# A change to a kernel

A Trainium2 kernel in raw Bass. Each change is traced through the code before it is run; then its result is given, and at the end why.

## The inputs

From the reference program:

~~~python
D_MODEL = 1024
BATCH = 1
SEQ = 256
DEPTH = 1
DILATED_PATTERNS = ((128, 1), (512, 4), (2048, 16))
N_GROUPS = len(DILATED_PATTERNS)
HEADS_PER_GROUP = 4
N_HEADS_A = N_GROUPS * HEADS_PER_GROUP
HEAD_DIM = 128
QKV_WIDTH = N_HEADS_A * HEAD_DIM
ATTN_OUT = HEADS_PER_GROUP * HEAD_DIM
CONV_DIM = D_MODEL
CONV_WIDTH = 31
D_FF = 2816
FFN_CONV_WIDTH = 3
N_BUCKETS = 32
MAX_DISTANCE = 2048
IN_WIDTH = 3 * QKV_WIDTH + 2 * CONV_DIM + 2 * D_MODEL
RMS_EPS = 1e-6
LN_EPS = 1e-5
NEG_INF = -1e30
CHUNK = 64
Q_BLOCK = 128
D_A = D_MODEL // 2
N_A = 64
H_A = D_A // N_A
LORA_W = max(32, int(round(1.8 * D_A ** 0.5 / 32)) * 32)
LORA_A = max(32, int(round(1.8 * D_A ** 0.5 / 32)) * 32)
LORA_G = max(32, int(round(0.6 * D_A ** 0.8 / 32)) * 32)
LNX_EPS = 64e-5
D_B = D_MODEL // 2
HD_B = 64
H_B = D_B // HD_B
D_FF_2 = ((8 * D_MODEL // 3 + 255) // 256) * 256
SHIFT_COLS = 3 * D_A + LORA_W + LORA_A + LORA_G
FOX_COLS = 3 * D_B + H_B
_drawn_inputs = setup_inputs
def setup_inputs(seed=0):
    out = dict(first_inputs(seed))
    for name, value in second_inputs(seed + 1).items():
        if name != "x":
            out[name + "_2"] = value
    return out
def setup_inputs(seed=0):
    import zlib
    import numpy as np
    out = dict(_drawn_inputs(seed))
    spreads = {}
    factors = {'b_gate': 7.942,
     'conv_ln_b': 3.286,
     'ffn_conv_b': 3.199,
     'ffn1_norm_2': 4.361,
     'mix_norm_2': 3.067,
     'rwkv_w_up_2': 8.0,
     'rwkv_a0_2': 8.0,
     'rwkv_k_k_2': 53.776,
     'rwkv_k_a_2': 6.026,
     'rwkv_lnx_g_2': 33.593,
     'rwkv_lnx_b_2': 64.0,
     'fox_f_bias_2': 2.793,
     'fox_q_norm_2': 8.0,
     'fox_k_norm_2': 8.0,
     'ffn2_norm_2': 4.808}
    for name, (base, spread) in spreads.items():
        noise = np.random.default_rng([zlib.crc32(name.encode()), seed]).standard_normal(out[name].shape)
        drawn = base * np.exp(spread * noise) if base else spread * noise
        out[name] = __import__('jax').numpy.asarray(drawn.astype(out[name].dtype))
    for name, factor in factors.items():
        out[name] = (out[name] * factor).astype(out[name].dtype)
    return out
~~~

## The kernel

This version passes the check below. Parts that the changes do not touch are left out, as marked.

~~~python
import math
from contextlib import ExitStack
import numpy as np
import concourse.bass as bass
from concourse import mybir
F32 = mybir.dt.float32
F32R = mybir.dt.float32r
ALU = mybir.AluOpType
ACT = mybir.ActivationFunctionType
AX = mybir.AxisListType
P = 128
T = 256
# ... lines 13 to 28 left out
NEG = -1e30
HALF = 512
HT = HALF // P
HD = 64
# ... lines 33 to 38 stand in the diff
GATES_2 = FOX + NH
RING = 3
CW = 2048
def bucket_runs():
# ... lines 43 to 62 left out
    def value(self, name):
        return self.count.get(name, 0)
    def one(self, name):
        self.count[name] = self.count.get(name, 0) + 1
        return 1
def block_pair(nc, inp, out, scratch, shifted):
    ctx = ExitStack()
    with ctx:
        S = Signals(nc, ctx)
        def sb(name, shape, dt=F32):
            return ctx.enter_context(nc.sbuf_tensor(name, shape, dt))
        bank = [ctx.enter_context(nc.psum_tensor(f"bank{b}", [P, 512], F32)) for b in range(8)]
        raw = [sb(f"w_raw{s}", [P, CW]) for s in range(RING)]
        w_hi = [sb(f"w_hi{s}", [P, CW], F32R) for s in range(RING)]
        w_lo = [sb(f"w_lo{s}", [P, CW], F32R) for s in range(RING)]
        X_hi, X_lo = sb("X_hi", [P, NT, T], F32R), sb("X_lo", [P, NT, T], F32R)
        Y_hi, Y_lo = sb("Y_hi", [P, NT, T], F32R), sb("Y_lo", [P, NT, T], F32R)
        x = sb("x", [P, TT, D])
        sq = sb("sq", [P, 4, 512])
        ident, ones, head_ones = sb("ident", [P, P]), sb("ones", [P, P]), sb("head_ones", [P, P])
        par = sb("par", [P, 5 * P])
        eps = sb("eps", [P, 4])
        stat = sb("stat", [P, 18])
        rcol, rstd, diag = sb("rcol", [P, 4]), sb("rstd", [P, T]), sb("diag", [P, TT, P])
        ARENA = 18700
        arena = sb("arena", [P, ARENA])
        def region(at, *shape):
            n = int(np.prod(shape))
            assert at + n <= ARENA
            v = arena[:, at:at + n]
            if len(shape) == 2:
                v = v.rearrange("p (a b) -> p a b", a=shape[0])
            if len(shape) == 3:
                v = v.rearrange("p (a b c) -> p a b c", a=shape[0], b=shape[1])
            return v
        def flat(v):
            return v.rearrange("p a b -> p (a b)")
        def pairs(b):
            return bank[b][:, :].rearrange("p (m t) -> p m t", m=2)
        def over(v, n):
            return v[:, None, :].to_broadcast([P, n, v.shape[1]])
# ... lines 104 to 107 left out
        at = 0
# ... lines 109 to 115 left out
        at = 0
# ... lines 117 to 128 left out
        for h in range(2):
            stage("fox_q_norm_2", 1, at + 1, inp["fox_q_norm_2"], HD * h)
# ... lines 131 to 133 left out
        at = 2 * P
        for name in ("ffn_conv_w", "conv_dw_w"):
            v = inp[name].rearrange("a k (r c) -> (a k r) c", c=P)
            first, done = at, 0
            while done < v.shape[0]:
                n = min(P - at % P, v.shape[0] - done)
                stage(name, at // P, at % P, v[done:done + n, :])
                at, done = at + n, done + n
# ... lines 142 to 269 left out
        ar = region(0, NCH * HT, 2 * CHUNK)
# ... lines 271 to 275 left out
        unshifted = region(14336, 4, T + 1)
        lora_in = region(15364, 2, T + 1)
        lora_act = region(15878, 2, T)
        lora_w = region(16390, 2, HALF)
# ... lines 280 to 289 stand in the diff
        fv = region(8192, TT, HALF)
        late_sq = region(5120, HT, T)
        gate_2a, gate_2b = region(6144, NT, T), region(9216, NT, T)
# ... lines 293 to 300 stand in the diff
        head_pick, head_spread = sb("head_pick", [P, 38]), sb("head_spread", [P, HT, P])
        head_rows = diag[0:64, 0, :]
        bank_of, reads, times = {}, {}, [0] * 3
        for n in [*range(A_PA), *range(B0, B_RP)]:
# ... lines 305 to 316 left out
            return bank[(early, late)[f // 4][f % 2]][:, c:c + T]
        def weighed(it):
            return bank[5 if it == UNITS - 2 else 7][:, 256:384]
        def all_read(before):
# ... lines 321 to 326 stand in the diff
        rden = small[:, 4:6]
        forget_col = small[:, 8:24].rearrange("p (t h) -> p t h", t=TT)
        dec_end = small[:, 24:40].rearrange("p (t c) -> p t c", t=HT)
        kept, q_gain = small[:, 56:60], small[:, 60:61]
        def second_constants(told, pool, g):
            g.memset(mask_2[:], 1.0).then_inc(S["pool_step"], told.one("pool_step"))
            g.memset(levels[:], 0.0).then_inc(S["pool_step"], told.one("pool_step"))
# ... lines 334 to 336 left out
            g.memset(resets[:, 0:T:CHUNK], 0.0).then_inc(S["pool_step"], told.one("pool_step"))
# ... lines 338 to 343 left out
            g.tensor_copy(head_pick[:, 6:8], head_ones[:, 0:P:HD]).then_inc(S["pool_step"], told.one("pool_step"))
            spread = head_spread[:, :, :].rearrange("p a (h d) -> p a h d", h=2)
            for q in range(2):
                g.affine_select(out=spread, in_=spread, compare_op=ALU.not_equal, fill=1.0, base=-32 * q,
                                pattern=[[-2, HT], [-1, 2], [0, HD]], channel_multiplier=1).then_inc(
                    S["pool_step"], told.one("pool_step"))
# ... lines 350 to 376 stand in the diff
                    pool.wait_ge(S[done], told.value(done))
        def by_chunk(v):
            return v.rearrange("p t (c s) -> p t c s", c=NCH)
        def ar_part(k):
# ... lines 381 to 386 stand in the diff
                    pe.wait_ge(S[f"bank{bank_of[n]}_read"], reads[n] - 1)
                if tokens:
                    by_tokens(n, n % RING, bank_of[n], steps=steps)
                else:
                    by_columns(n, n % RING, bank_of[n], fresh=fresh, midway=midway, steps=steps)
            def to_tokens(src, c, t, h, o):
                return pe.matmul(o, head(src, h, t, slice(c * CHUNK, (c + 1) * CHUNK)),
                                 head(ident, h, slice(HD * h, HD * (h + 1))), start=True, stop=True)
            def all_to_tokens(src, b):
                for c in range(NCH):
                    for t in range(HT):
                        u = c * HT + t
                        for h in range(2):
                            mm = to_tokens(src, c, t, h, head(bank[b + u // 8], h, slice(u % 8 * CHUNK, u % 8 * CHUNK + CHUNK)))
# ... lines 401 to 436 left out
            pe.wait_ge(S["masks_ready"], 1)
# ... lines 438 to 446 left out
            for tt in range(TT):
                mm = pe.matmul(bank[3][:, 256 + tt * NH:256 + (tt + 1) * NH], forget[32:32 + NH, tt * P:(tt + 1) * P],
                               ident[32:32 + NH, 32:32 + NH], start=True, stop=True)
# ... lines 450 to 460 left out
            for c in range(NCH):
                if c == 1:
                    pe.wait_ge(S["bonus_read"], 2)
                for k, (src, b) in enumerate(((b_dec, 4 + 2 * (c % 2)), (k_dec, 5 + 2 * (c % 2)))):
                    if c > 1:
                        pe.wait_ge(S["masked"], 2 * (c - 2) + k + 1)
                    for t in range(HT):
                        for h in range(2):
                            mm = pe.matmul(head(bank[b], h, slice(t * P, (t + 1) * P)),
                                           head(src, h, t, slice(c * CHUNK, (c + 1) * CHUNK)),
                                           head(ar, h, c * HT + t), start=True, stop=True)
                    mm.then_inc(S["chunk_scores"], told.one("chunk_scores"))
            pe.wait_ge(S["masked"], 2 * NCH - 2)
            all_to_tokens(b_dec, 4).then_inc(S["units_turned"], told.one("units_turned"))
            pe.wait_ge(S["masked"], 2 * NCH)
            all_to_tokens(k_dec, 6).then_inc(S["units_turned"], told.one("units_turned"))
            pe.wait_ge(S["turned_copied"], 2)
            all_to_tokens(v_s, 4).then_inc(S["units_turned"], told.one("units_turned"))
            columns(B_FOX + 3, steps=(0, 1))
# ... lines 480 to 513 stand in the diff
                if n > 1:
# ... lines 515 to 523 stand in the diff
                if n == 1:
                    columns(B_FOX + 3, steps=(4, 5))
                else:
                    second_product(n - 1, 1)
                if n == LEVELS:
# ... lines 529 to 533 left out
                elif n < LEVELS:
# ... lines 535 to 537 left out
            second_product(LEVELS, 1)
            columns(B_GA, steps=(0, 1))
            for c in range(NCH):
# ... lines 541 to 545 left out
                def cell(b, t, h):
                    return head(bank[b], h, slice(t * CHUNK, (t + 1) * CHUNK))
                def mul(o, left, right, start, stop):
                    return pe.matmul(o, left, right, start=start, stop=stop, skip_group_check=True)
                def decayed(k, u, h):
                    return head(ar, h, u, slice(k * CHUNK, (k + 1) * CHUNK))
                pe.wait_ge(S["xt_added"], 2 * LEVELS)
                if c > 0:
                    pe.wait_ge(S["w_copied"], c)
                mm = each(lambda t, h, u: mul(cell(4, t, h), head(m_k, h, u, slice(0, CHUNK)), head(v_tok, h, u),
                                              t == 0, not c and t == HT - 1))
                if c:
                    pe.wait_ge(S["state"], c)
                    mm = each(lambda t, h, u: mul(cell(4, t, h), decayed(0, u, h), head(state_t, h, t), False,
                                                  t == HT - 1))
                mm.then_inc(S["w_summed"], told.one("w_summed"))
                if c > 0:
                    pe.wait_ge(S["y_copied"], c)
                each(lambda t, h, u: mul(cell(7, t, h), head(v_tok, h, u), head(m_k, h, u, slice(CHUNK, P)),
                                         t == 0, False))
# ... lines 566 to 571 stand in the diff
                    S["sa_summed"], told.one("sa_summed"))
                if c < NCH - 1:
                    each(lambda t, h, u: mul(cell(6, t, h), head(k_tok, h, u), head(v_tok, h, u), t == 0, False))
                    pe.wait_ge(S["sa_copied"], c + 1)
                    each(lambda t, h, u: mul(cell(6, t, h), head(b_tok, h, u), head(sa_s, h, t), False,
                                             t == HT - 1)).then_inc(S["state_summed"], told.one("state_summed"))
                if c == NCH - 1:
                    columns(B_GA, steps=(1, 2))
                pe.wait_ge(S["sa_copied"], c + 1)
                each(lambda t, h, u: mul(cell(7, t, h), head(sa_s, h, t), head(m_b, h, u, slice(CHUNK, P)),
                                         False, t == HT - 1)).then_inc(S["y_summed"], told.one("y_summed"))
            columns(B_GA, steps=(2, 3))
            pe.wait_ge(S["y_copied"], NCH)
# ... lines 585 to 597 left out
            def f_scores(it):
# ... lines 599 to 605 left out
                for h in range(2):
                    mm = pe.matmul(bank[4 + h][:, 0:w], head(fq, h, t, slice(i * P, (i + 1) * P)),
                                   head(fk, h, t, slice(0, w)), start=True, stop=True)
# ... lines 609 to 619 left out
            for it in range(FUNITS):
# ... lines 621 to 636 left out
                for b in range(2 * (i + 1)):
                    mm = pe.transpose(bank[6][:, b * P:(b + 1) * P], fs_t[:, it % 2, b * P:(b + 1) * P], ident[:])
# ... lines 639 to 648 left out
                for h in range(2):
                    for kb in range(i + 1):
                        b = h * (i + 1) + kb
                        c = (2 * t + h) * HD
                        mm = pe.matmul(head(bank[7], h, slice(0, P)), fv[:, kb, c:c + HD],
# ... lines 654 to 665 left out
        def act_mixer(told, act, a, split, spread, state):
            def copies(ready, count, dst, b, name):
                act.wait_ge(S[ready], count)
                for f in range(2):
                    done = name
                    a.activation(flat(dst[:, 8 * f:8 * f + 8, :]), bank[b + f][:, :], ACT.Copy).then_inc(
                        S[done], told.one(done))
# ... lines 673 to 680 left out
            for ready, b, dst, gain, done in (("decay_in", 6, dec, "rwkv_w0_2", "decay_read"),
                                              ("rate_in", 4, rate, "rwkv_a0_2", "rate_read")):
                act.wait_ge(S[ready], 1)
                for t in range(HT):
                    a.activation(dst[:, t, :], bank[b + t // 2][:, t % 2 * T:t % 2 * T + T], ACT.Sigmoid,
                                 bias=col(gain, t)).then_inc(S[done], told.one(done))
# ... lines 687 to 697 left out
            for f in range(2):
                a.activation(flat(g_out[:, 2 * f:2 * f + 2, :]), bank[6 + f][:, :], ACT.Copy).then_inc(
# ... lines 700 to 712 left out
            a.activation(flat(dec_prev), flat(dec_prev), ACT.Exp, scale=-EXP_HALF).then_inc(
                S["decays"], told.one("decays"))
            a.activation(flat(dec), flat(dec_inv), ACT.Exp, scale=-EXP_HALF).then_inc(
                S["decays"], told.one("decays"))
            a.activation(flat(dec_inv), flat(dec_inv), ACT.Exp, scale=EXP_HALF).then_inc(
                S["decays"], told.one("decays"))
            for n in range(B_FOX + 1, B_FOX + 5):
                split(n)
# ... lines 721 to 727 stand in the diff
                v = [a.activation(fv[:, t, 256 * j:256 * j + 256], bank[bank_of[m]][:, t * T:t * T + T],
                                  ACT.Copy, scale=rcol[:, t:t + 1]) for t in range(TT)]
                v[1].then_inc(S[f"bank{bank_of[m]}_read"], 1)
            for n in range(1, LEVELS + 1):
                if n == 4:
# ... lines 733 to 739 stand in the diff
            v_tokens(1)
            for c in range(NCH):
                act.wait_ge(S["w_summed"], c + 1)
                a.activation(flat(w_s), bank[4][:, 0:T], ACT.Copy).then_inc(S["w_copied"], told.one("w_copied"))
                act.wait_ge(S["sa_summed"], c + 1)
                a.activation(flat(sa_s), bank[5][:, 0:T], ACT.Copy).then_inc(S["sa_copied"], told.one("sa_copied"))
                act.wait_ge(S["y_summed"], c + 1)
                a.activation(y_t[:, :, c * CHUNK:(c + 1) * CHUNK],
                             bank[7][:, 0:T].rearrange("p (t s) -> p t s", t=HT), ACT.Copy).then_inc(
                    S["y_copied"], told.one("y_copied"))
            for k, (src, e) in enumerate(((fq, 0), (fk, 0), (y_t, 2))):
# ... lines 751 to 756 left out
                a.activation(flat(late_sq), flat(src), ACT.Square).then_inc(S["late_squared"], told.one("late_squared"))
                act.wait_ge(S["head_sums"], k + 2)
                a.activation(head_rows, bank[3][0:64, 256:384], ACT.Sqrt, bias=eps[0:64, e:e + 1], scale=1.0 / HD).then_inc(
# ... lines 760 to 771 left out
            for it in range(FUNITS):
# ... lines 773 to 775 left out
                a.activation(fpT[:, 0:w], bank[6][:, 0:w], ACT.Copy).then_inc(S["fpT_ready"], told.one("fpT_ready"))
                act.wait_ge(S["f_pv_done"], it + 1)
                a.activation(Y_hi[:, HT + t, i * P:(i + 1) * P], bank[7][:, 0:P], ACT.Copy).then_inc(
# ... lines 779 to 785 left out
                if it == 3:
                    act.wait_ge(S["y_ready"], 1)
                    a.activation(Y_hi[:, 0:HT, :], y_t, ACT.Copy).then_inc(S["y_hi"], told.one("y_hi"))
            for n in range(B_FP, ffn_at[2]):
                if n >= B_WO:
                    split(n + 2)
                if n == B_FP:
                    for g, lo in ((gate_2a, 0), (gate_2b, 4)):
                        for m in range(B_GA + lo, B_GA + lo + 4):
                            act.wait_ge(S[f"bank{bank_of[m]}_read"], reads[m])
                        a.activation(flat(g), flat(g), ACT.Sigmoid).then_inc(S["gate_2"], told.one("gate_2"))
                        if lo == 0:
                            split(B_FP + 2)
                for p in ((0, 1) if n == B_WO - 1 else (2, 3) if n == B_WO else ()):
                    act.wait_ge(S["mixed"], 4 + p + 1)
                    a.activation(X_hi[:, 2 * p:2 * p + 2, :], gate_2a[:, 2 * p:2 * p + 2, :], ACT.Copy).then_inc(
# ... lines 802 to 804 left out
        def dve_mixer(told, dve, v, split, diagonals, out_bank, state):
# ... lines 806 to 809 left out
            v.tensor_scalar(q_gain, col("fox_q_norm_2"), HD ** -0.5, None, ALU.mult).then_inc(
# ... lines 811 to 845 left out
            v.tensor_scalar(nabs, z, -1.0, None, ALU.mult).then_inc(S["dve_step"], told.one("dve_step"))
# ... lines 847 to 872 left out
            v.tensor_scalar(z, z, 0.0, None, ALU.min).then_inc(S["dve_step"], told.one("dve_step"))
            dve.wait_ge(S["dve_step"], told.value("dve_step"))
            v.tensor_tensor(nabs, nabs, z, ALU.subtract).then_inc(S["dve_step"], told.one("dve_step"))
# ... lines 876 to 886 left out
            v.tensor_tensor(flat(k_s), flat(k_s), flat(rate_scaled), ALU.mult).then_inc(
                S["dve_step"], told.one("dve_step"))
            v.tensor_tensor(flat(rate), flat(rate), flat(kk), ALU.mult).then_inc(S["dve_step"], told.one("dve_step"))
# ... lines 890 to 892 left out
            for t in range(HT):
                done = "rk_ready" if t == HT - 1 else "dve_step"
                v.scalar_tensor_tensor(out=early[:, t, :], in0=r_s[:, t, :], scalar=col("rwkv_r_k_2", t),
                                       in1=k_s[:, t, :], op0=ALU.mult, op1=ALU.mult).then_inc(S[done], told.one(done))
                dve.wait_ge(S[done], told.value(done))
# ... lines 898 to 903 left out
            v.tensor_tensor(flat(b_dec), flat(rate), flat(dec_inv), ALU.mult).then_inc(
                S["dve_step"], told.one("dve_step"))
            dve.wait_ge(S["dve_step"], told.value("dve_step"))
            v.tensor_tensor(flat(k_dec), flat(k_s), flat(dec_inv), ALU.mult).then_inc(
# ... lines 908 to 916 left out
            v.tensor_copy(dec_end, dec[:, :, CHUNK - 1:T:CHUNK]).then_inc(S["decayed"], told.one("decayed"))
            dve.wait_ge(S["decayed"], told.value("decayed"))
            dve.wait_ge(S["bonus_in"], 1)
            for f in range(2):
                v.tensor_tensor(flat(bonus[:, 2 * f:2 * f + 2, :]), bank[6 + f][:, :],
                                flat(v_s[:, 2 * f:2 * f + 2, :]), ALU.mult).then_inc(
                    S["bonus_read"], told.one("bonus_read"))
            dve.wait_ge(S["masks_ready"], 1)
            for c in range(NCH):
                for k, (dst, b) in enumerate(((m_b, 4), (m_k, 5))):
                    dve.wait_ge(S["chunk_scores"], 2 * c + k + 1)
                    v.tensor_tensor(dst[:, HT * c:HT * (c + 1), :],
                                    bank[b + 2 * (c % 2)][:, :].rearrange("p (t s) -> p t s", t=HT),
                                    over(mask_2[:], HT), ALU.mult).then_inc(S["masked"], told.one("masked"))
            dve.wait_ge(S["masked"], told.value("masked"))
            dve.wait_ge(S["bonus_read"], told.value("bonus_read"))
# ... lines 933 to 942 stand in the diff
            split(B_FOX + 4)
# ... lines 944 to 956 stand in the diff
                    split(B_FOX + (5, 6, 6, 7)[n - 1])
                if n == 1:
                    out_bank(B_FOX + 3, fk[:, 2:4, :])
                grow(n, 1)
            dve.wait_ge(S["xt_added"], told.value("xt_added"))
            for c in range(NCH - 1):
# ... lines 963 to 965 left out
                    v.tensor_tensor(state_t, state_t, src, ALU.add).then_inc(S["dve_step"], told.one("dve_step"))
                    dve.wait_ge(S["dve_step"], told.value("dve_step"))
                v.tensor_tensor(state_t, state_t if c else src,
                                dec_end[:, :, c:c + 1].to_broadcast([P, HT, CHUNK]), ALU.mult).then_inc(
# ... lines 970 to 972 left out
            for f in range(2):
                o = flat(y_t[:, 2 * f:2 * f + 2, :])
                v.scalar_tensor_tensor(out=o, in0=bank[4 + f][:, :], scalar=-1.0 / HD, in1=o, op0=ALU.mult,
# ... lines 976 to 980 left out
            for k in range(3):
# ... lines 982 to 986 left out
                for t in range(HT):
# ... lines 988 to 990 left out
                    done = name or "dve_step"
                    v.scalar_tensor_tensor(out=q, in0=o, scalar=q_gain if k == 0 else col("fox_k_norm_2"),
                                           in1=q, op0=ALU.mult, op1=ALU.mult).then_inc(S[done], told.one(done))
                    dve.wait_ge(S[done], told.value(done))
            def y_normed():
                dve.wait_ge(S["factors_spread"], 4)
                for t in range(HT):
                    o = bank[6 + t // 2][:, t % 2 * T:t % 2 * T + T]
                    done = "normed_by_head" if t % 2 else "dve_step"
                    v.tensor_tensor(y_t[:, t, :], y_t[:, t, :], o, ALU.mult).then_inc(S[done], told.one(done))
                    dve.wait_ge(S[done], told.value(done))
# ... lines 1002 to 1033 left out
            for it in range(FUNITS):
# ... lines 1035 to 1057 left out
                if it == 1:
                    v.tensor_tensor(flat(y_t), flat(y_t), flat(bonus), ALU.add).then_inc(
                        S["dve_step"], told.one("dve_step"))
                    dve.wait_ge(S["dve_step"], told.value("dve_step"))
                if it == 2:
                    v.tensor_tensor(flat(y_t), flat(y_t), flat(g_out), ALU.mult).then_inc(
# ... lines 1064 to 1076 left out
                        v.tensor_tensor(o, o, pairs(p), ALU.mult).then_inc(S["dve_step"], told.one("dve_step"))
# ... lines 1078 to 1086 left out
                    v.tensor_tensor(gb, gb, pairs(4 + p), ALU.mult).then_inc(S["dve_step"], told.one("dve_step"))
# ... lines 1088 to 1164 left out
        def _(pool):
            told = Count()
            g = nc.gpsimd
            def diagonal(v, base, pattern, name=None):
                done = name or "pool_step"
                g.affine_select(out=v, in_=v, compare_op=ALU.not_equal, fill=1.0, base=base,
                                pattern=pattern, channel_multiplier=1).then_inc(S[done], told.one(done))
                pool.wait_ge(S[done], told.value(done))
            g.memset(par_in, 0.0).then_inc(S["par_cleared"], told.one("par_cleared"))
            pool.wait_ge(S["par_cleared"], told.value("par_cleared"))
            g.memset(ident[:], 0.0).then_inc(S["pool_step"], told.one("pool_step"))
            pool.wait_ge(S["pool_step"], told.value("pool_step"))
            diagonal(ident[:], 0, [[-1, P]], "constants")
# ... lines 1178 to 1193 left out
            g.memset(head_ones[0:HD, 0:HD], 1.0).then_inc(S["pool_step"], told.one("pool_step"))
            pool.wait_ge(S["pool_step"], told.value("pool_step"))
            g.memset(head_ones[HD:P, HD:P], 1.0).then_inc(S["pool_step"], told.one("pool_step"))
# ... lines 1197 to 1216 left out
            g.tensor_tensor(sq[:, 0, :], flat(conv[:, 0:2, :]), flat(conv[:, 2:4, :]), ALU.add).then_inc(
                S["pool_step"], told.one("pool_step"))
            pool.wait_ge(S["pool_step"], told.value("pool_step"))
            g.tensor_tensor(sq[:, 0, :], sq[:, 0, :], flat(conv[:, 4:6, :]), ALU.add).then_inc(
# ... lines 1221 to 1225 left out
            for p in range(1, 4):
# ... lines 1227 to 1229 left out
                done = "pool_step" if p < 3 else "tiles_added"
                g.tensor_tensor(sq[:, 0, :], sq[:, 0, :], sq[:, p, :], ALU.add).then_inc(S[done], told.one(done))
# ... lines 1232 to 1241 left out
            low_of(LOW_BY_POOL[0])
            pool.wait_ge(S["decay_summed"], HT)
            g.tensor_tensor(flat(dec_prev), flat(dec_inv), flat(dec), ALU.subtract).then_inc(
                S["sums"], told.one("sums"))
# ... lines 1246 to 1259 stand in the diff
                S["forget_landed"], 16)
            pool.wait_ge(S["forget_landed"], 16)
            g.tensor_tensor(forget_first, forget_rows[:, :, 0:P], over(causal[:, P:T], NH), ALU.add).then_inc(
                S["forget_added"], told.one("forget_added"))
            pool.wait_ge(S["forget_added"], told.value("forget_added"))
            g.tensor_tensor(forget_rows, forget_rows, over(causal[:], NH), ALU.add).then_inc(
# ... lines 1266 to 1268 left out
        def _(act):
# ... lines 1270 to 1272 left out
            def split(n):
# ... lines 1274 to 1279 left out
                a.activation(w_hi[slot][:, :], raw[slot][:, :], ACT.Copy).then_inc(S["w_hi"], told.one("w_hi"))
# ... lines 1281 to 1306 left out
            def spread():
                state["spread"] += 1
                act.wait_ge(S["spread"], state["spread"])
                a.activation(rstd[:], bank[3][:, 0:T], ACT.Copy).then_inc(S["rstd"], told.one("rstd"))
                act.wait_ge(S["rstd"], told.value("rstd"))
            def high_part(f, gain, ends):
# ... lines 1313 to 1315 left out
                a.activation(X_hi[:, f, :], turned_place(f, ends), ACT.Copy, scale=gain_col(gain, f)).then_inc(
# ... lines 1317 to 1341 left out
            for q in range(4):
                high_part(2 * q, first_gain, 0)
                act.wait_ge(S[FIRST_PARTS[q]], 16)
                c, name = slice(512 * q, 512 * (q + 1)), "w_hi_first" if q < 3 else "w_hi"
                a.activation(w_hi[0][:, c], raw[0][:, c], ACT.Copy).then_inc(S[name], told.one(name))
                high_part(2 * q + 1, first_gain, 0)
            state["upd"] += 1
            for h in range(2):
                c = slice(1024 * h, 1024 * (h + 1))
                name = "w_hi" if h else "w_hi_first"
                act.wait_ge(S["w_landed1" if h else "w_half_landed"], 16)
                a.activation(w_hi[1][:, c], raw[1][:, c], ACT.Copy).then_inc(S[name], told.one(name))
# ... lines 1354 to 1357 left out
            def feed(k):
# ... lines 1359 to 1371 left out
                def val_part(i):
                    if k == 0:
# ... lines 1374 to 1376 left out
                        a.activation(act_t, flat(acc[:, 0]), ACT.Gelu_apprx_tanh).then_inc(
                            S["act_gate"], told.one("act_gate"))
                def f_part(i):
# ... lines 1380 to 1382 left out
                    a.activation(flat(Y_hi[:, 2 * (i % 2):2 * (i % 2) + 2, :]), f_t, ACT.Copy).then_inc(
# ... lines 1384 to 1423 left out
            def silu_rows(r):
# ... lines 1425 to 1433 left out
                a.activation(dst[:, 4 + 2 * (r % 2):6 + 2 * (r % 2), :], conv[:, 2 * r:2 * r + 2, :],
                             ACT.Copy).then_inc(S["silu_hi"], told.one("silu_hi"))
# ... lines 1436 to 1442 left out
            def attn_high(it):
                j, i = divmod(it, TT)
                act.wait_ge(S["pv_done"], it + 1)
                a.activation(Y_hi[:, j, i * P:(i + 1) * P], weighed(it), ACT.Copy).then_inc(
# ... lines 1447 to 1449 left out
            for it in range(UNITS):
# ... lines 1451 to 1456 left out
                if nb > 4:
                    a.activation(pT[:, 512:nb * P], bank[7][:, 0:(nb - 4) * P], ACT.Copy).then_inc(
                        S["act_step"], told.one("act_step"))
                k = min(nb, 4) * P
                a.activation(pT[:, 0:k], bank[6][:, 0:k], ACT.Copy).then_inc(S["pT_ready"], told.one("pT_ready"))
# ... lines 1462 to 1483 left out
            for n in range(A_PA, A_END):
# ... lines 1485 to 1493 left out
                if n == A_WO - 1 or n == A_WO:
                    for p in (0, 1) if n < A_WO else (2, 3):
                        act.wait_ge(S["mixed"], p + 1)
                        a.activation(X_hi[:, 2 * p:2 * p + 2, :], mixed_a[:, 2 * p:2 * p + 2, :], ACT.Copy).then_inc(
# ... lines 1498 to 1518 left out
            for t in range(TT):
# ... lines 1520 to 1522 left out
                a.activation(o, o, ACT.Copy, scale=stat[:, 8 + t:9 + t]).then_inc(S["out_high"], told.one("out_high"))
        @block.vector
        def _(dve):
# ... lines 1526 to 1537 left out
            def diagonals(invert=True):
# ... lines 1539 to 1545 left out
                v.tensor_scalar(diag[:, 0, :], ident[:], rcol[:, c:c + 1], None, ALU.mult).then_inc(
                    S["dve_step"], told.one("dve_step"))
                v.tensor_scalar(diag[:, 1, :], ident[:], rcol[:, c + 1:c + 2], None, ALU.mult).then_inc(
# ... lines 1549 to 1560 left out
            def out_bank(n, dst, other=None):
# ... lines 1562 to 1564 left out
                v.tensor_tensor(dst, pairs(b), over(rstd[:], 2), ALU.mult).then_inc(S[f"bank{b}_read"], 1)
# ... lines 1566 to 1622 left out
            def feed(k):
                b0, before = ffn_at[k], FPAIRS * state["ffn"]
                state["ffn"] += 1
                def convolve(side, i, done, ready):
                    dve.wait_ge(S[ready], i * 2 + 2)
                    for back in (1, 2):
                        for m in range(2):
                            if back == 2:
                                dve.wait_ge(S[done], told.value(done) - 1)
                            o = acc[:, side, m, back:T]
                            v.scalar_tensor_tensor(out=o, in0=u_t[:, side, m * T:m * T + T - back],
                                                   scalar=tap(side, i, m, 2 - back), in1=o, op0=ALU.mult,
                                                   op1=ALU.add).then_inc(S[done], told.one(done))
                def evacuate(side, i, name):
# ... lines 1637 to 1639 left out
                    v.tensor_tensor(u_t[:, side].rearrange("p (m t) -> p m t", m=2), pairs(2 * (i % 2) + side),
                                    over(rstd[:], 2), ALU.mult).then_inc(S[name], told.one(name))
# ... lines 1642 to 1654 left out
                def product(i):
                    dve.wait_ge(S["act_gate"], before + i + 1)
                    v.tensor_tensor(f_t, act_t, flat(acc[:, 1]) if k == 0 else u_t[:, 1], ALU.mult).then_inc(
                        S["f_ready"], told.one("f_ready"))
# ... lines 1659 to 1795 left out
            for it in range(UNITS):
# ... lines 1797 to 1823 left out
                if it == 4:
                    dve.wait_ge(S["dve_step"], told.value("dve_step"))
                    dve.wait_ge(S["centred"], 1)
                    v.tensor_tensor(conv, conv, over(ln_std, NT), ALU.mult).then_inc(
# ... lines 1828 to 1847 left out
                    v.tensor_tensor(gc, gc, pairs(p), ALU.mult).then_inc(S["dve_step"], told.one("dve_step"))
# ... lines 1849 to 1895 left out
        def _(pe):
# ... lines 1897 to 2073 left out
            pe.transpose(bank[0][:, 0:NT], gain_in, ident[0:NT, 0:NT]).then_inc(S["par_turned"], told.one("par_turned"))
# ... lines 2075 to 2222 left out
~~~

## The check

Each version is built for the chip and then run in the instruction-level simulator with its race detector on. The run must end, and the outputs must be finite and agree with the reference within bounds. A version can fail by a data race, a semaphore race, a deadlock, NaN or inf, wrong values, a read of memory that it has not written, or a refusal by the build. The simulator fills memory that was never written with NaN and refuses most reads of bytes that still belong to an earlier tile.

## Change 1, to the kernel above

~~~diff
--- before.py
+++ after.py
@@ -33,6 +33,7 @@
 NH = HALF // HD
 CHUNK = 64
 NCH = T // CHUNK
+BLOCK = 32
 LORA = 160
 SHIFT = 3 * HALF + LORA
 FOX = SHIFT + 3 * HALF
@@ -280,10 +281,12 @@
         early = region(17414, HT, T)
         rate_scaled = b_dec
         forget = region(18440, T)
-        x_inv, xt_inv = region(4096, NCH * HT, CHUNK), region(5120, NCH * HT, CHUNK)
+        x_blocks, xt_blocks = region(4096, NCH * HT, BLOCK), region(4608, NCH * HT, BLOCK)
+        xt_inv = region(5120, NCH * HT, CHUNK)
         m_b, m_k = region(6144, NCH * HT, 2 * CHUNK), region(9216, NCH * HT, 2 * CHUNK)
         b_tok, k_tok, v_tok = (region(11264 + 1024 * j, NCH * HT, CHUNK) for j in range(3))
-        half_1, half_n = region(14336, 2, 8 * CHUNK), region(15360, 2, 8 * CHUNK)
+        half_1, half_n = region(14336, 2, 8 * BLOCK), region(15360, 2, 8 * BLOCK)
+        m_blocks = region(14848, NCH * HT, BLOCK)
         y_t = region(14336, HT, T)
         state_t, w_s, sa_s = (region(15360 + 256 * j, HT, CHUNK) for j in range(3))
         fq, fk = region(16384, HT, T), region(17408, HT, T)
@@ -293,8 +296,8 @@
         fs_t, fpT = region(11264, 2, 512), region(12288, 512)
         forget_rows, forget_first = region(0, NH, T), region(12800, NH, P)
         mask_2 = sb("mask_2", [P, 2 * CHUNK])
-        levels = sb("levels", [P, 6, CHUNK])
-        eye = sb("eye", [P, CHUNK])
+        levels = sb("levels", [P, 5, BLOCK])
+        eye = sb("eye", [P, BLOCK])
         resets = sb("resets", [P, T])
         causal = sb("causal", [P, T])
         small = sb("small", [P, 68])
@@ -321,6 +324,7 @@
             return [max([0] + [reads[n] for n in reads if n < before and bank_of[n] == b]) for b in range(3)]
         EXP_HALF = math.exp(-0.5)
         LEVELS = 5
+        QUADRANTS = 4
         FUNITS = HT * TT
         nmax = small[:, 0:4].rearrange("p (b h) -> p b h", b=2)
         den = small[:, 64:68].rearrange("p (b h) -> p b h", b=2)
@@ -350,27 +354,29 @@
                 pool.wait_ge(S["pool_step"], told.value("pool_step"))
             for h in range(2):
                 a, b = HD * h, HD * (h + 1)
-                g.tensor_copy(eye[a:b, :], ident[a:b, a:b]).then_inc(S["pool_step"], told.one("pool_step"))
-                pool.wait_ge(S["pool_step"], told.value("pool_step"))
                 for k in range(2):
                     v = mask_2[a:b, k * CHUNK:(k + 1) * CHUNK]
                     g.affine_select(out=v, in_=v, compare_op=ALU.is_ge, fill=0.0, base=k - 1,
                                     pattern=[[1, CHUNK]], channel_multiplier=-1).then_inc(
                         S["pool_step"], told.one("pool_step"))
                     pool.wait_ge(S["pool_step"], told.value("pool_step"))
-            for n in range(LEVELS + 1):
+            for q in range(QUADRANTS):
+                c = slice(BLOCK * q, BLOCK * (q + 1))
+                g.tensor_copy(eye[c, :], ident[c, c]).then_inc(S["pool_step"], told.one("pool_step"))
+            pool.wait_ge(S["pool_step"], told.value("pool_step"))
+            for n in range(LEVELS):
                 w = 2 ** n
                 both = levels[:, n, :].rearrange("p (b t) -> p b t", t=2 * w)
                 g.memset(both[:, :, w:2 * w], 1.0).then_inc(S["pool_step"], told.one("pool_step"))
                 pool.wait_ge(S["pool_step"], told.value("pool_step"))
-                for h in range(2):
-                    v = both[HD * h:HD * (h + 1)]
-                    blocks = CHUNK // (2 * w)
+                for q in range(QUADRANTS):
+                    v = both[BLOCK * q:BLOCK * (q + 1)]
+                    blocks = BLOCK // (2 * w)
                     g.affine_select(out=v, in_=v, compare_op=ALU.is_ge, fill=0.0, base=0,
                                     pattern=[[-2 * w, blocks], [0, 2 * w]], channel_multiplier=1).then_inc(
                         S["pool_step"], told.one("pool_step"))
                     pool.wait_ge(S["pool_step"], told.value("pool_step"))
-                    done = "masks_ready" if n == LEVELS and h else "pool_step"
+                    done = "masks_ready" if n == LEVELS - 1 and q == QUADRANTS - 1 else "pool_step"
                     g.affine_select(out=v, in_=v, compare_op=ALU.is_ge, fill=0.0, base=w - 1,
                                     pattern=[[2 * w, blocks], [0, 2 * w]], channel_multiplier=-1).then_inc(
                         S[done], told.one(done))
@@ -381,6 +387,8 @@
             return ar.rearrange("p (c t) (k s) -> p t c k s", c=NCH, k=2)[:, :, :, k, :]
         def head(v, h, *rest):
             return v[(slice(HD * h, HD * (h + 1)), *rest)]
+        def quadrant(v, q, *rest):
+            return v[(slice(BLOCK * q, BLOCK * (q + 1)), *rest)]
         def pe_mixer(told, pe, state, by_columns, by_tokens, by_rows, rows_to_tokens, turn_late_half, spread):
             def columns(n, fresh=None, tokens=False, midway=None, steps=(0, NT)):
                 if steps[0] == 0:
@@ -480,34 +488,48 @@
             pe.wait_ge(S["xt_first"], 1)
             pe.wait_ge(S["turned_copied"], 4)
             for u in range(NCH * HT):
-                for h in range(2):
-                    mm = pe.matmul(head(bank[6 + u // 8], h, slice(u % 8 * CHUNK, u % 8 * CHUNK + CHUNK)),
-                                   head(xt_inv, h, u), head(ident, h, slice(HD * h, HD * (h + 1))),
-                                   start=True, stop=True)
+                for q in range(QUADRANTS):
+                    mm = pe.matmul(quadrant(bank[6], q, slice(u * BLOCK, (u + 1) * BLOCK)), quadrant(xt_blocks, q, u),
+                                   quadrant(ident, q, slice(q * BLOCK, (q + 1) * BLOCK)), start=True, stop=True)
             mm.then_inc(S["units_turned"], told.one("units_turned"))
             columns(B_FOX + 3, steps=(1, 4))
             def product(b, left, right, f):
                 for i in range(8):
+                    for q in range(QUADRANTS):
+                        mm = pe.matmul(quadrant(bank[b], q, slice(i * BLOCK, (i + 1) * BLOCK)), left(f, i, q),
+                                       right(f, i, q), start=True, stop=True)
+                return mm
+            def x_of(f, i, q):
+                return quadrant(x_blocks, q, 8 * f + i)
+            def xt_of(f, i, q):
+                return quadrant(xt_blocks, q, 8 * f + i)
+            def n_of(f, i, q):
+                return quadrant(half_n, q, f, slice(i * BLOCK, (i + 1) * BLOCK))
+            def p_of(f, i, q):
+                return quadrant(half_1, q, f, slice(i * BLOCK, (i + 1) * BLOCK))
+            def corner_product(b, left, right, below, f):
+                for i in range(8):
                     for h in range(2):
-                        mm = pe.matmul(head(bank[b], h, slice(i * CHUNK, (i + 1) * CHUNK)), left(f, i, h),
-                                       right(f, i, h), start=True, stop=True)
+                        mm = pe.matmul(quadrant(bank[b], 2 * h + below, slice(i * BLOCK, (i + 1) * BLOCK)),
+                                       left(f, i, h), right(f, i, 2 * h + 1 - below), start=True, stop=True)
                 return mm
-            def x_of(f, i, h):
-                return head(x_inv, h, 8 * f + i)
-            def xt_of(f, i, h):
-                return head(xt_inv, h, 8 * f + i)
-            def n_of(f, i, h):
-                return head(half_n, h, f, slice(i * CHUNK, (i + 1) * CHUNK))
-            def p_of(f, i, h):
-                return head(half_1, h, f, slice(i * CHUNK, (i + 1) * CHUNK))
+            def corner_of(f, i, h):
+                return quadrant(m_b, 2 * h, 8 * f + i, slice(BLOCK, CHUNK))
+            def p_below(f, i, h):
+                return p_of(f, i, 2 * h + 1)
             def first_product(n, f):
                 done = 2 * (n - 1) + f
-                pe.wait_ge(S["off_ready"], done + 1)
+                if n < LEVELS:
+                    pe.wait_ge(S["off_ready"], 2 * QUADRANTS + done + 1)
                 if done > 0:
                     pe.wait_ge(S["p1_copied"], done)
                 if n > 1:
                     pe.wait_ge(S["x_added"], done - 1)
-                product(4, n_of, x_of, f).then_inc(S["p1"], told.one("p1"))
+                if n < LEVELS:
+                    mm = product(4, n_of, x_of, f)
+                else:
+                    mm = corner_product(4, corner_of, x_of, 1, f)
+                mm.then_inc(S["p1"], told.one("p1"))
             def second_product(n, f):
                 done = 2 * (n - 1) + f
                 pe.wait_ge(S["p1_copied"], done + 1)
@@ -515,9 +537,11 @@
                     pe.wait_ge(S["xt_added"], done - 1)
                 if n < LEVELS:
                     product((6, 5)[f], xt_of, p_of, f)
-                product((7, 3)[f], p_of, xt_of, f).then_inc(S["p2"], told.one("p2"))
-            pe.wait_ge(S["turned_copied"], 8)
-            pe.wait_ge(S["turned_copied"], 6)
+                    mm = product((7, 3)[f], p_of, xt_of, f)
+                else:
+                    mm = corner_product((7, 3)[f], p_below, xt_of, 0, f)
+                mm.then_inc(S["p2"], told.one("p2"))
+            pe.wait_ge(S["turned_copied"], 7)
             pe.wait_ge(S["forget_read"], 1)
             for n in range(1, LEVELS + 1):
                 first_product(n, 0)
@@ -566,6 +590,8 @@
                 if c:
                     each(lambda t, h, u: mul(cell(7, t, h), head(state_t, h, t), decayed(1, u, h), False, False))
                 pe.wait_ge(S["w_copied"], c + 1)
+                if c % 2 == 0:
+                    pe.wait_ge(S["off_ready"], 2 * QUADRANTS + 2 * (LEVELS - 1) + QUADRANTS * (c // 2 + 1))
                 if c > 0:
                     pe.wait_ge(S["sa_copied"], c)
                 each(lambda t, h, u: mul(cell(5, t, h), head(xt_inv, h, u), head(w_s, h, t), True, True)).then_inc(
@@ -721,7 +747,9 @@
             copies("units_turned", 1, b_tok, 4, "turned_copied")
             copies("units_turned", 2, k_tok, 6, "turned_copied")
             copies("units_turned", 3, v_tok, 4, "turned_copied")
-            copies("units_turned", 4, x_inv, 6, "turned_copied")
+            act.wait_ge(S["units_turned"], 4)
+            a.activation(flat(x_blocks), bank[6][:, :], ACT.Copy).then_inc(
+                S["turned_copied"], told.one("turned_copied"))
             def v_tokens(j):
                 m = B_FOX + 4 + j
                 act.wait_ge(S["chunk_used"], m + 1)
@@ -733,7 +761,7 @@
                     v_tokens(0)
                 for f in range(2):
                     act.wait_ge(S["p1"], 2 * (n - 1) + f + 1)
-                    a.activation(half_1[:, f, :], bank[4][:, :], ACT.Copy).then_inc(
+                    a.activation(half_1[:, f, :], bank[4][:, 0:T], ACT.Copy).then_inc(
                         S["p1_copied"], told.one("p1_copied"))
                 if n in (1, 2, 4):
                     split(B_FOX + (5, 6, 6, 7)[n - 1])
@@ -933,10 +961,11 @@
             split(B_FOX + 3)
             out_bank(B_FOX + 1, fq[:, 2:4, :])
             dve.wait_ge(S["units_turned"], 2)
-            v.tensor_tensor(xt_inv, m_b[:, :, 0:CHUNK], over(levels[:, 0, :], NCH * HT), ALU.mult).then_inc(
+            dve.wait_ge(S["off_ready"], 2 * QUADRANTS)
+            v.tensor_tensor(xt_blocks, m_blocks, over(levels[:, 0, :], NCH * HT), ALU.mult).then_inc(
                 S["dve_step"], told.one("dve_step"))
             dve.wait_ge(S["dve_step"], told.value("dve_step"))
-            v.tensor_tensor(xt_inv, xt_inv, over(eye[:], NCH * HT), ALU.add).then_inc(
+            v.tensor_tensor(xt_blocks, xt_blocks, over(eye[:], NCH * HT), ALU.add).then_inc(
                 S["xt_first"], told.one("xt_first"))
             dve.wait_ge(S["xt_first"], told.value("xt_first"))
             out_bank(B_FOX + 2, fk[:, 0:2, :])
@@ -944,13 +973,19 @@
             def grow(n, f):
                 dve.wait_ge(S["p2"], 2 * (n - 1) + f + 1)
                 if n < LEVELS:
-                    o = flat(x_inv[:, 8 * f:8 * f + 8, :])
-                    v.tensor_tensor(o, o, bank[(6, 5)[f]][:, :], ALU.add).then_inc(
+                    o = flat(x_blocks[:, 8 * f:8 * f + 8, :])
+                    v.tensor_tensor(o, o, bank[(6, 5)[f]][:, 0:T], ALU.add).then_inc(
                         S["x_added"], told.one("x_added"))
-                o = flat(xt_inv[:, 8 * f:8 * f + 8, :])
-                v.tensor_tensor(o, o, bank[(7, 3)[f]][:, :], ALU.add).then_inc(
-                    S["xt_added"], told.one("xt_added"))
-            dve.wait_ge(S["turned_copied"], 8)
+                    o = flat(xt_blocks[:, 8 * f:8 * f + 8, :])
+                    v.tensor_tensor(o, o, bank[(7, 3)[f]][:, 0:T], ALU.add).then_inc(
+                        S["xt_added"], told.one("xt_added"))
+                else:
+                    for h in range(2):
+                        done = "xt_added" if h else "dve_step"
+                        v.tensor_copy(quadrant(xt_inv, 2 * h, slice(8 * f, 8 * f + 8), slice(BLOCK, CHUNK)),
+                                      quadrant(bank[(7, 3)[f]], 2 * h, slice(0, T)).rearrange(
+                                          "p (u s) -> p u s", s=BLOCK)).then_inc(S[done], told.one(done))
+            dve.wait_ge(S["turned_copied"], 7)
             for n in range(1, LEVELS + 1):
                 grow(n, 0)
                 if n in (1, 2, 4):
@@ -1246,14 +1281,33 @@
             pool.wait_ge(S["forget"], 1)
             by_head = bass.AP(scratch.tensor, scratch.offset, [[T, NH], [1, T]])
             pool.dma_start(by_head, forget[32:32 + NH, :]).then_inc(S["forget_stored"], 16)
-            pool.wait_ge(S["xt_first"], 1)
-            for n in range(1, LEVELS + 1):
+            def units(f):
+                return slice(8 * f, 8 * f + 8)
+            def diagonal_block(q):
+                return slice(BLOCK * (q % 2), BLOCK * (q % 2 + 1))
+            for f in range(2):
+                pool.wait_ge(S["masked"], 4 * f + 3)
+                for q in range(QUADRANTS):
+                    g.tensor_copy(quadrant(m_blocks, q, units(f)), quadrant(m_b, q, units(f), diagonal_block(q))).then_inc(
+                        S["off_ready"], told.one("off_ready"))
+            pool.wait_ge(S["off_ready"], told.value("off_ready"))
+            for n in range(1, LEVELS):
                 for f in range(2):
                     if n > 1:
                         pool.wait_ge(S["p1"], 2 * (n - 2) + f + 1)
-                    g.tensor_tensor(half_n[:, f, :].rearrange("p (u s) -> p u s", u=8),
-                                    m_b[:, 8 * f:8 * f + 8, 0:CHUNK], over(levels[:, n, :], 8), ALU.mult).then_inc(
+                    g.tensor_tensor(half_n[:, f, :].rearrange("p (u s) -> p u s", u=8), m_blocks[:, units(f), :],
+                                    over(levels[:, n, :], 8), ALU.mult).then_inc(
                         S["off_ready"], told.one("off_ready"))
+            pool.wait_ge(S["xt_first"], 1)
+            for h in range(2):
+                g.memset(quadrant(xt_inv, 2 * h + 1, slice(0, NCH * HT), slice(0, BLOCK)), 0.0).then_inc(
+                    S["pool_step"], told.one("pool_step"))
+            pool.wait_ge(S["pool_step"], told.value("pool_step"))
+            for f in range(2):
+                pool.wait_ge(S["xt_added"], 2 * (LEVELS - 2) + f + 1)
+                for q in range(QUADRANTS):
+                    g.tensor_copy(quadrant(xt_inv, q, units(f), diagonal_block(q)),
+                                  quadrant(xt_blocks, q, units(f))).then_inc(S["off_ready"], told.one("off_ready"))
             pool.wait_ge(S["forget_stored"], 16)
             pool.wait_ge(S["y_summed"], NCH)
             pool.dma_start(forget_rows, bass.AP(scratch.tensor, scratch.offset, [[0, P], [T, NH], [1, T]])).then_inc(
~~~

### Trace

1. Hunks in order.
- `BLOCK = 32`.
- Arena, in floats: `x_blocks` 4096..4608, `xt_blocks` 4608..5120, `xt_inv` 5120..6144, `half_1` 14336..14848, `m_blocks` 14848..15360, `half_n` 15360..15872.
- `levels` becomes [P,5,32], `eye` [P,32].
- `QUADRANTS = 4`.
- Pool builds `eye` and `levels` per quadrant; `masks_ready` moves to n=4, q=3.
- Helper `quadrant`.
- PE: 32×32 turning into bank 6, 32×32 `product`, new `corner_product`, new `off_ready` count.
- PE: corner in `second_product`; `turned_copied` 8/6 becomes 7.
- PE: new `off_ready` wait before bank 5.
- ACT: one copy of bank 6 into `x_blocks`.
- ACT: `half_1` from `bank[4][:, 0:T]`.
- DVE: waits `off_ready` 8, builds `xt_blocks`.
- DVE: `grow` on blocks, corner copies into `xt_inv`.
- Pool: `xt_first` wait moves; it writes `m_blocks`, `half_n`, zeros and diagonal blocks of `xt_inv`.

2. Constants. `both` has 32/(2w) blocks: 16 at n=0, 4 at n=2, 1 at n=4. The selects keep rows b·2w ≤ p ≤ b·2w+w−1, and the memset marks columns w..2w−1 of each block. The quadrant slices replace the head slices with the same partition-relative bases. `masks_ready` rises once. The four `eye` copies read and write the same partitions and are followed by a `pool_step` wait.

3. Does `masked` cover what Pool reads? Chunk c raises it to 2c+1 (`m_b`) and 2c+2 (`m_k`). Units 0..7 are chunks 0 and 1, complete at 3; units 8..15 are complete at 7. `4 * f + 3` gives 3 and 7. Quadrant q holds rows 32·(q%2).. of its head, and `diagonal_block(q)` takes the matching columns.

4. `off_ready` by hand. The eight `m_blocks` copies give 1..8, levels 1..4 give 9..16, and the `xt_inv` copies give 17..20 (f=0) and 21..24 (f=1).
- DVE waits 8: all copies.
- Pool waits its own 8 before reading `m_blocks` across instructions.
- `first_product` waits 8+done+1: 9 at (1,0), 12 at (2,1), 16 at (4,1).
- The chunk loop waits 8+8+4 = 20 at c=0 and 24 at c=2, matching chunks 0–1 and 2–3.

Could an f=1 copy supply part of the 20? The Trainium skill, "GPSIMD Engine Reference", states that every core pops every instruction in turn and that an instruction completes only when all eight have signalled, idle ones included. Increment 21 therefore cannot precede 20.

5. `turned_copied` totals 2+2+2+1 = 7, and both waits ask 7. Bank 6 is rewritten after count 4 (`k_tok` copied). It takes 16 units × 32 = 512 columns on four quadrants, so ACT's whole-bank read is fully written. The dropped wait on 6 is implied by 7.

6. Algebra. `m_b` holds Nᵀ, with the earlier token on the partition. For n<5, `product(4, n_of, x_of)` gives N·X, then X += X·N·X and Xᵀ += (N·X)ᵀ·Xᵀ, now inside 32-blocks. Levels w=1..16 complete each block.
- At n=5 with `below`=1, `corner_of` sits at quadrant 2h, columns 32:64, `x_of` at quadrant 2h, and the output P = N21·X11 lands on quadrant 2h+1.
- With `below`=0, `p_below` and `xt_of` are both at 2h+1, and the output Pᵀ·X22ᵀ = (X22·N21·X11)ᵀ lands on quadrant 2h.
- DVE copies that into columns 32:64 of quadrant 2h, the upper corner of Xᵀ.

The old code added this corner to a zero; a copy gives the same value.

7. Who writes all of `xt_inv`? Even quadrants: columns 0:32 by Pool, 32:64 by DVE. Odd quadrants: 0:32 by the memset, 32:64 by Pool. The four parts are disjoint and complete. The memset follows `xt_first`, which follows `units_turned` 2, the old condition for these bytes. Pool waits `pool_step` before raising 17..24. PE reads after `xt_added` 10 and `off_ready` 20 or 24. `xt_added` sits on the h=1 copy, the later of two on the strict-FIFO DVE queue, with no dependence between them.

8. Level hazards. `x_added` and `xt_added` reach 7+f at level 4, and the n=5 products wait done−1 = 7+f. Pool reads `xt_blocks` at `2 * (LEVELS - 2) + f + 1` = 7+f, after the last add, and only PE reads run beside it. `half_n[f]` is rewritten after `p1` of the previous level. At n=5 ACT copies all partitions of `bank[4][:, 0:T]`; quadrants 0 and 2 keep finite earlier products and are not used.

9. PSUM. Every new matmul is `start=True, stop=True`, so nothing accumulates. Do different row tiles collide? The Trainium skill, "PSUM — Partial Sum Buffer", measures the collision for two row tiles writing one bank × quadrant; it also quotes AWS's stricter per-bank wording. In `product`, row tile q writes quadrant q only. The corners map rows 0/64 to quadrants 1/3 and rows 32/96 to quadrants 0/2. Where a quadrant changes row tile, a wait lies between: `p1_copied` ≥ done for bank 4, `xt_added` ≥ done−1 for banks 7 and 3, `xt_added` 10 before the chunk loop.

10. Operand legality. New matmuls start at partition 96 for `lhsT`, `rhs` and output. The Trainium skill, "TensorE: Matmul & The Clock Gate", lists 0/32/64/96 as tile positions, the row taken from the operands' start and the column from the output's. In every new call both operands share a start. No printed line of the earlier version starts a matmul at 96. Pool touches SBUF only. DVE's two-SBUF-input instructions start at partition 0.

11. Moved writes over older data.
- `xt_blocks` is written after `units_turned` 2, whereas 4608..5120 was formerly first rewritten after count 4. The earlier tenant is placed in lines 271 to 275, left out. Count 2 covers PE's reads of `b_dec` and `k_dec`, not those of `v_s`.
- `m_blocks` (after `masked` 3) overlies `unshifted`, and `half_n` (after `masked` 7) overlies `lora_in`. Their readers are left out; `masked` follows `bonus_in`, `chunk_scores` and the writing of `b_dec` and `k_dec`.
- `y_t` and `state_t` reuse these bytes later. Pool's last `m_blocks` read is increment 16, which PE awaits long before `y_summed`.

No printed line shows a conflict.

12. Deadlock? DVE now waits on Pool at 8. Pool needs `forget` 1 and `masked` 7, and DVE raises `masked` before that wait. The raiser of `forget` is left out. Pool's waits on `p1` and `xt_added` 7 and 8 need only `off_ready` ≤ 16, already issued. PE's wait for 20 comes after `xt_added` 10. The printed chain has no cycle.

13. Weighing. Counts, coverage and algebra close on printed lines, and no fault is certain. The riskiest new access is DVE's earlier write of `xt_blocks`, ordered by `dve.wait_ge(S["units_turned"], 2)` against `b_dec` and `k_dec`, with the tenant's placement unprinted. Next come the matmuls at partition 96, which the tile-position rule allows. The forecast is a pass, with a build refusal and a data race as the residual risks.

Verdict before the run: it passes the check (chance of passing: 66 in 100).

### Result

The version failed with a data race.

~~~text
RaceCondition: Serialization hazard (Pool instruction with Q7 core 2 writing SBUF partitions 32-47 then Pool instruction with Q7 core 0 writing SBUF partitions 32-47): the earlier instruction is Pool instruction #147 and engine Pool is only synchronized with Pool instructions through #145 when the current instruction issues; two Q7 cores both reading, or both writing, the same 16 SBUF partitions at the same time can corrupt data and hang the Pool engine (seen on trn2 hardware). Make the Pool engine wait for the earlier instruction's completion before it issues the current one.
Earlier instruction:
I-745 :  PL TensorTensor wait:S[p1]>=6 out=[dt.float32@arena_set+15616:[[18700, 128], [1, 256]]] in=[dt.float32@arena_set+15104:[[18700, 128], [1, 256]], dt.float32@levels_set+128:[[160, 128], [0, 8], [1, 32]]] op=AluOpType.mult  update:S[off_ready]++1
Current instruction:
I-747 :  PL Memset wait:S[xt_first]>=1 out=[dt.float32@arena_set+603520:[[18700, 32], [64, 16], [1, 32]]] mode=Const constant=0  update:S[pool_step]++1
~~~

## Trying a fix

The message pairs two Pool writes of partitions 32-47. I-745 is the level product for n=4, f=1 (`p1` >= 6, `half_n`, start partition 0, so core 2 serves 32-47). I-747 is the first `xt_inv` memset, starting at partition 32, so core 0 serves them. `p1` 6 follows PE's wait for `off_ready` 8+5+1 = 14, which covers only #145 (n=3, f=1); `xt_first` needs only `off_ready` 8. Increments 15 and 16 are unawaited. The change's quadrant memset set this off. A repair can await `off_ready` 16 before it; one wait after the level loop covers both products and leaves the loop's order alone. Elsewhere, `m_blocks` copies are awaited at 8, the memsets by `pool_step`, and the `xt_inv` copies reach the `forget_first` add through PE's wait for 24 and `y_summed`.

~~~diff
--- before.py
+++ after.py
@@ -1299,4 +1299,5 @@
                                     over(levels[:, n, :], 8), ALU.mult).then_inc(
                         S["off_ready"], told.one("off_ready"))
+            pool.wait_ge(S["off_ready"], told.value("off_ready"))
             pool.wait_ge(S["xt_first"], 1)
             for h in range(2):
~~~

At the new wait `told.value` is 8 + 8 = 16, all raised by Pool instructions already issued, so no cycle arises and no later count shifts. Both unawaited products then finish before any Pool instruction starting at partition 32, 64 or 96. Increments 17 to 24 come after the wait. What remains is a fault hidden behind this one: the corner products, the `xt_inv` copies or an unprinted tenant of the arena. The printed waits cover these, so a pass is likely. Chance of passing: 82 in 100.

The patched version passed the check.

The passing run confirms that the wait for `off_ready` 16 closes the fault. It is a real completion order, giving up only the overlap between the last `half_n` products and the first memset. The patched version was not run on a chip. "any Pool instruction starting at partition 32, 64 or 96" is too wide: the `m_blocks` copies come earlier. "The printed waits cover these" guesses about the unprinted tenant. No other printed place needs mending.

## Why change 1 failed

Two Q7 cores must not both write the same 16 partitions at once, a rule that the message gives, and separate bytes do not lift it. In the earlier kernel the printed lines after this loop were waits, a `dma_start` and then `g.tensor_tensor` calls on all partitions, with no write starting at another partition.

The Trainium skill, "GPSIMD Engine Reference", agrees that consecutive Pool instructions are no barrier between cores. On trn2, such a meeting has been seen to corrupt data and hang the engine, as the message says; whether the cores meet depends on timing, and this version was not run on a chip.

The trace in hindsight. Step 7 stopped short at a true sentence: "The memset follows `xt_first`, which follows `units_turned` 2, the old condition for these bytes." It checked the memset only against users of `xt_inv`'s bytes. No step set it beside the `g.tensor_tensor` just before it. Step 4 cited the GPSIMD page for completion order and left out its no-barrier warning.

The printed code showed the change of shape: a 128-partition write, then a 32-partition write starting at partition 32, with no wait on `off_ready` between. Other printed changes of that kind on Pool have a wait on Pool's own count, such as the one from the `m_blocks` copies to the `half_n` products, or on a count that another engine raises, such as `masked` before the `m_blocks` copies and `y_summed` before the `forget_first` sum.

The counts of steps 3 to 5 and 8 hold on recount. Step 13's forecast of a pass was false: it named a data race as a residual risk, but placed it at DVE's write of `xt_blocks`, not on Pool. The two risks ranked there stand unchanged in the patched version, which passed in the simulator.

To carry over. When a change puts a Pool compute instruction after an earlier one, adjacent or not, that starts at another partition, and both write (or both read) common partitions through different cores, check that a wait or an explicit drain orders it after the earlier one's completion, even where their bytes are disjoint. The wait may be on the earlier one's own count or on a count that another engine raises only after that completion.
